# A change to a kernel

A Trainium2 kernel in raw Bass. Each change is traced through the code before it is run; then its result is given, and at the end why.

## The inputs

From the reference program:

~~~python
D_MODEL = 1024
BATCH = 1
SEQ = 512
DEPTH = 1
CHUNK = 64
Q_BLOCK = 128
POOL_WIDTH = D_MODEL // 2
POOL_WINDOWS = (2, 4, 8, 16)
N_POOL_GROUPS = len(POOL_WINDOWS)
POOL_GROUP = POOL_WIDTH // N_POOL_GROUPS
SB_HEAD_DIM = 64
SB_HEADS = (D_MODEL // 2) // SB_HEAD_DIM
SB_WIDTH = SB_HEADS * SB_HEAD_DIM
IN_WIDTH = POOL_WIDTH + 3 * SB_WIDTH
N_BRANCHES = 2
D_FF = 4 * D_MODEL
RMS_EPS = 1e-6
DEPTH_2 = 2
MIX_WIDTH = D_MODEL
MLA_HEADS = 8
MLA_NOPE_DIM = 64
MLA_ROPE_DIM = 32
MLA_V_DIM = 64
MLA_Q_LORA = 384
MLA_KV_LORA = 256
MLA_WIDTH = MLA_HEADS * MLA_V_DIM
ROPE_THETA = 10000.0
CONV_CH = MIX_WIDTH - MLA_WIDTH
CONV_GROUPS = 8
CONV_K = 31
IN_COLS = MLA_Q_LORA + MLA_KV_LORA + MLA_ROPE_DIM + 2 * CONV_CH
D_FF_2 = 2816
FFN_CONV_K = 3
EPS = 1e-6
_drawn_inputs = setup_inputs
def setup_inputs(seed=0):
    out = dict(first_inputs(seed))
    for name, value in second_inputs(seed + 1).items():
        if name != "x":
            out[name + "_2"] = value
    return out
def setup_inputs(seed=0):
    import zlib
    import numpy as np
    out = dict(_drawn_inputs(seed))
    spreads = {}
    factors = {'g_pre_mix': 2.958,
     'pool_scale': 4.649,
     'b_gate': 8.0,
     'g_post_mix': 3.762,
     'g_pre_mlp': 4.089,
     'g_post_mlp': 4.772,
     'g_mix_2': 8.0,
     'g_q_2': 8.0,
     'g_kv_2': 8.0,
     'b_dw_conv_2': 7.993,
     'g_conv_ln_2': 32.679,
     'b_conv_ln_2': 29.356,
     'g_ffn_2': 7.875,
     'b_dw_ffn_2': 8.0,
     'g_final_2': 7.784}
    for name, (base, spread) in spreads.items():
        noise = np.random.default_rng([zlib.crc32(name.encode()), seed]).standard_normal(out[name].shape)
        drawn = base * np.exp(spread * noise) if base else spread * noise
        out[name] = __import__('jax').numpy.asarray(drawn.astype(out[name].dtype))
    for name, factor in factors.items():
        out[name] = (out[name] * factor).astype(out[name].dtype)
    return out
~~~

## The kernel

This version passes the check below. Parts that the changes do not touch are left out, as marked.

~~~python
from contextlib import ExitStack
import concourse.bass as bass
from concourse import mybir
P = 128
D = 1024
S = 512
KT = D // P
FIRST_TURNED = 6
TT = S // P
# ... lines 10 to 15 stand in the diff
PAIRS = HALF // (2 * HEAD)
WINDOWS = (2, 4, 8, 16)
LEFT = 16
FF1 = 4096
F1T = FF1 // P
F1G = FF1 // CW
Q0 = (0, P, P, 3 * P)
L_OFF = (P + 6 * P, P + 3 * P, P, 0)
# ... lines 24 to 58 left out
C_PRE, C_PSC, C_BG, C_POST, C_PMLP, C_QMLP = 0, 8, 12, 28, 36, 44
N_ROWS1 = 52
L_MIX, L_GQ, L_GKV, L_BDW, L_GLN, L_BLN, L_FFN, L_BFF = 0, 8, 11, 13, 17, 21, 25, 33
L_LAST = 77
N_ROWS2 = L_LAST + len(LAST_TAPS) * (HALF // P)
L_TAP, L_FTAP = 128, 256
# ... lines 65 to 71 left out
N_OUT = N_PB1 + HT
N_UP = N_OUT + 2 * KT
# ... lines 74 to 142 left out
def two_blocks(nc, x, g_pre_mix, w_in, w_pool_mix, pool_scale, w_br_pool, w_br_sb, w_gate, b_gate,
# ... lines 144 to 146 left out
    with ExitStack() as ctx:
        def sb(name, shape, dt=F32):
            return ctx.enter_context(nc.sbuf_tensor(name, shape, dt))
        def sem(name):
            return ctx.enter_context(nc.semaphore(name))
# ... lines 152 to 168 left out
        x_t = sb("x_t", [P, KT, S])
        h_hi = sb("h_hi", [P, KT, S], F32R)
        h_lo = sb("h_lo", [P, KT, S], F32R)
        w_raw = sb("w_raw", [P, SLOTS, CW])
        w_hi = sb("w_hi", [P, SLOTS, CW], F32R)
        w_lo = sb("w_lo", [P, SLOTS, CW], F32R)
# ... lines 175 to 180 left out
        ones = sb("ones", [P, P])
        tri = sb("tri", [P, 2, P], F32R)
        cols1 = sb("cols1", [P, N_ROWS1])
# ... lines 184 to 189 left out
        sq = sb("sq", [P, 4, S])
        tri_f = sq[:, 3, 0:2 * P].rearrange("p (a n) -> p a n", a=2)
        ssum = sb("ssum", [P, S])
        var = sb("var", [P, S])
        rs0 = sb("rs0", [P, S])
        rs1 = sb("rs1", [P, S])
        rstd = sb("rstd", [P, 2, S])
        tok = sb("tok", [P, 8, TT])
        soft = sb("soft", [P, 4, 4])
        eps_col = sb("eps_col", [P, 1])
# ... lines 200 to 224 left out
        mixg = arena[:, 0:8, :]
        xinc = arena[:, 8:12, :]
        act1 = arena
        relu = sq
        x_sq = arena[:, 12:20, :]
# ... lines 230 to 255 left out
        trig_q = (arena[:, 4, :], rstd[:, 1, :])
# ... lines 257 to 259 left out
        pts = [arena[:, n, :] for n in range(4)] + [sq[:, n, :] for n in range(4)]
        kq_hi, kq_lo = ([[h[:, 2 * q + hd, :] for hd in range(2)] for q in range(2)] for h in (h_hi, h_lo))
        kk_hi, kk_lo = ([[h[:, 4 + 2 * q + hd, :] for hd in range(2)] for q in range(2)] for h in (h_hi, h_lo))
# ... lines 263 to 266 left out
        zp = arena_flat[:, 22 * S:22 * S + 4 * ZPAD].rearrange("p (j n) -> p j n", j=4)
        cz = arena[:, 27:31, :]
        y_out = arena[:, 8:16, :].rearrange("p (t a) n -> p t (a n)", t=TT)
        y_sq = arena[:, 18:26, :]
        gain_fin = arena[:, 30:32, :].rearrange("p a n -> p (a n)")
        bank_a = ctx.enter_context(nc.psum_tensor("bank_a", [P, 4, S], F32))
        bank_b = ctx.enter_context(nc.psum_tensor("bank_b", [P, 4, S], F32))
# ... lines 274 to 279 stand in the diff
        conv_banks = (bank_a[:, 0, :], bank_b[:, 3, :], bank_b[:, 1, :], bank_b[:, 1, :])
        def x_bank(f):
            return bank_a[:, f, :] if f < 4 else bank_b[:, f - 2, :] if f < FIRST_TURNED else bank_a[:, f - FIRST_TURNED, :]
        def q_bank(i, hd):
            return first_q_banks[hd] if i == 0 else next_q_banks[hd]
        def k_bank(i):
            return first_k_bank if i == 0 else next_k_bank
# ... lines 287 to 304 left out
        w_used = sem("w_used")
# ... lines 306 to 315 left out
        cols_out = sem("cols_out")
        sq_ready = sem("sq_ready")
        sq_added = sem("sq_added")
        stat_ready = sem("stat_ready")
        var_ready = sem("var_ready")
        ln_ready = sem("ln_ready")
        guess_ready = sem("guess_ready")
# ... lines 323 to 328 stand in the diff
        stage_round = sem("stage_round")
        stage_ready = sem("stage_ready")
        u_out = sem("u_out")
        v_out = sem("v_out")
        qk_out = sem("qk_out")
        vt_made = sem("vt_made")
        z_ready = sem("z_ready")
# ... lines 336 to 362 left out
        mix_out = sem("mix_out")
        xinc_ready = sem("xinc_ready")
        x_new = sem("x_new")
        x_new1 = sem("x_new1")
        xg_round = sem("xg_round")
        xg_ready = sem("xg_ready")
# ... lines 369 to 426 left out
        def _(sp_):
# ... lines 428 to 569 left out
            sp_.dma_start(gain_fin, g_final.rearrange("(a d) -> a d", a=1).broadcast_to((P, D))).then_inc(gain_land, 16)
# ... lines 571 to 577 left out
        def _(pool):
            steps = 0
            def made(ins):
# ... lines 581 to 599 left out
            def add_squares(count, before_sq, before_add, before_stat):
                for t in range(1, count):
                    pool.wait_ge(sq_ready, before_sq + t + 1)
                    if t == 1 and before_stat:
                        pool.wait_ge(stat_ready, before_stat)
                    if t > 1:
                        pool.wait_ge(sq_added, before_add + t - 1)
                    nc.gpsimd.tensor_tensor(ssum[:, :], sq[:, 0, :] if t == 1 else ssum[:, :], sq[:, t % 4, :],
                                            ALU.add).then_inc(sq_added, 1)
# ... lines 609 to 613 left out
            def pool_group(g):
# ... lines 615 to 620 left out
                src, d, turn = u_pad[:, g, :], 1, 0
                while d < w:
                    lo = LEFT - (w - 2 * d)
                    dst = wsum[:, turn % 2, :]
                    pstep(nc.gpsimd.tensor_tensor(dst[:, lo:LEFT + S], src[:, lo:LEFT + S], src[:, lo - d:LEFT + S - d],
                                                  ALU.add))
                    src, d, turn = dst, 2 * d, turn + 1
                pstep(nc.gpsimd.tensor_tensor(head16[:, 0:w], src[:, LEFT:LEFT + w], consts[:, 4:4 + w], ALU.mult))
                pstep(nc.gpsimd.tensor_tensor(pooled[:, g, 0:w], head16[:, 0:w], pooled[:, g, 0:w], ALU.subtract))
                dst = wsum[:, turn % 2, LEFT + w:LEFT + S]
                pstep(nc.gpsimd.tensor_scalar(dst, src[:, LEFT + w:LEFT + S], 1.0 / w, None, ALU.mult))
                nc.gpsimd.tensor_tensor(pooled[:, g, w:S], dst, pooled[:, g, w:S], ALU.subtract).then_inc(pool_ready, 1)
                pool.wait_ge(pool_ready, g + 1)
            pool.wait_ge(pos_land, 32)
            pool.wait_ge(pool_step, 1)
# ... lines 636 to 641 stand in the diff
                pool.wait_ge(sq_added, added0 + KT - 1)
                def diagonals(j):
                    for r in range(GROUPS):
                        if j > 0:
                            pool.wait_ge(diag_used, was[diag_used.name] + (j - 1) * GROUPS + r + 1)
                        c = L_TAP + r * (HALF // LANES) + j * SHIFTS
                        taps = cols_all[:, l, c:c + SHIFTS].unsqueeze(2).broadcast_to((P, SHIFTS, LANES))
# ... lines 649 to 652 left out
                add_squares(KVT, sq0 + KT, added0 + KT - 1, was["stat_ready"] + 1)
                add_squares(QT, sq0 + KT + KVT, added0 + KT + KVT - 2, was["stat_ready"] + 2)
# ... lines 655 to 657 left out
                pool.wait_ge(stat_ready, was["stat_ready"] + 4)
                add_squares(KT, sq0 + KT + KVT + QT + HT, added0 + KT + KVT + QT + HT - 4, was["stat_ready"] + 4)
        @block.scalar
        def _(act):
            def split1(n, i=0, per=0):
                s = n % SLOTS
                act.wait_ge(w_land[s], i * (16 * per // SLOTS) + landed1(n))
                if n >= SLOTS:
                    act.wait_ge(w_used, i * per + (n - SLOTS + 1))
                nc.scalar.activation(w_hi[:, s, :], w_raw[:, s, :], ACT.Copy).then_inc(w_round, 1)
            def rsqrt_guess(number):
                act.wait_ge(var_ready, number)
                nc.scalar.activation(rs0[:, :], var[:, :], ACT.Ln).then_inc(ln_ready, 1)
                act.wait_ge(ln_ready, number)
                nc.scalar.activation(rs1[:, :], rs0[:, :], ACT.Exp, scale=-0.5).then_inc(guess_ready, 1)
            def square(src, t, before_sq, before_add):
                if t >= 4:
                    act.wait_ge(sq_added, before_add + max(t - 4, 1))
                nc.scalar.activation(sq[:, t % 4, :], src, ACT.Square).then_inc(sq_ready, 1)
            def tokens_guess(number, c):
                act.wait_ge(tok_step, 5 * number + 2)
                nc.scalar.activation(tok[:, 3, c], tok[:, 2, c], ACT.Ln).then_inc(tok_guess, 1)
                act.wait_ge(tok_guess, 2 * number + 1)
                nc.scalar.activation(tok[:, 4, c], tok[:, 3, c], ACT.Exp, scale=-0.5).then_inc(tok_guess, 1)
# ... lines 682 to 688 left out
            def input_squares(t):
                act.wait_ge(x_land[t], 16)
                nc.scalar.activation(x_junk[t], x_in[t], ACT.Square, accum_out=tok[:, 0, t:t + 1]).then_inc(tok_sq, 1)
            def input_hi(f):
                act.wait_ge(xt_made, f + 1)
                nc.scalar.activation(h_hi[:, f, :], x_bank(f), ACT.Copy,
                                     scale=cols1[:, C_PRE + f:C_PRE + f + 1]).then_inc(h_round, 1)
            def input_copy(f):
                act.wait_ge(h_ready, f + 1)
                nc.scalar.activation(x_t[:, f, :], x_bank(f), ACT.Copy).then_inc(xt_out, 1)
# ... lines 699 to 711 left out
            nc.scalar.activation(tok[:, 3, :], tok[:, 2, :], ACT.Ln).then_inc(in_guess, 1)
            act.wait_ge(in_guess, 1)
            nc.scalar.activation(tok[:, 4, :], tok[:, 3, :], ACT.Exp, scale=-0.5).then_inc(in_guess, 1)
# ... lines 715 to 723 left out
            nc.scalar.activation(tri[:, :, :], tri_f, ACT.Copy).then_inc(tri_made, 1)
            def round_qk(i):
                for n, (dst, src) in enumerate(((q_hi[i % 2], q_f), (k_hi[i % 2], k_f))):
                    act.wait_ge(qk_out, 2 * i + n + 1)
                    nc.scalar.activation(dst, src, ACT.Copy).then_inc(stage_round, 1)
# ... lines 729 to 743 left out
            for g in range(STEPS + 1):
                m = g - 1
                ended = ended_in(g - 1) if g else [("uv", 0, 2)]
                if g == STEPS - 1:
                    act.wait_ge(pool_ready, HT)
                    for t in range(HT):
                        nc.scalar.activation(pool_hi[:, t, :], pooled[:, t, :], ACT.Copy).then_inc(pool_round, 1)
# ... lines 751 to 753 left out
                if g < STEPS:
# ... lines 755 to 758 left out
                    nc.scalar.activation(la[:, g % 2, 0:n], la[:, g % 2, 0:n], ACT.Exp, scale=-1.0).then_inc(soft_step, 1)
                    act.wait_ge(soft_step, 2 * g + 2)
                    nc.scalar.activation(la[:, g % 2, 0:n], la[:, g % 2, 0:n], ACT.Ln, bias=1.0).then_inc(soft_ready, 1)
                if g >= 1:
                    act.wait_ge(c_ready, m + 1)
                    nc.scalar.activation(at[:, m % 2, 0:z_size(m)], bank_a[:, m % 2, 0:z_size(m)], ACT.Exp).then_inc(attn_exp, 1)
                if g < STEPS:
                    off = L_OFF[3 - g % 4]
                    act.wait_ge(sp_step, 2 * g + 2)
                    nc.scalar.activation(l_hi[:, g // 4 % 2, off:off + n], sp[:, g % 2, 0:n], ACT.Copy).then_inc(l_round, 1)
                if g >= 1:
# ... lines 770 to 772 left out
                    nc.scalar.activation(at_hi[:, m % 2, 0:z_size(m)], at[:, m % 2, 0:z_size(m)], ACT.Copy).then_inc(attn_round, 1)
# ... lines 774 to 784 left out
            def round_o(t):
                act.wait_ge(o_out, 2 * t + 2)
                nc.scalar.activation(o_hi[:, t, :], o_f[:, t, :], ACT.Copy).then_inc(o_round, 1)
# ... lines 788 to 794 left out
            def sigmoid_gates(q):
                for t in range(4 * q, 4 * q + 4):
                    nc.scalar.activation(gates[:, t, :], gates[:, t, :], ACT.Sigmoid,
                                         bias=cols1[:, C_BG + t:C_BG + t + 1]).then_inc(gate_ready, 1)
            split1(N_SB0 + HT - 1)
            act.wait_ge(w_used, N_MIX + 1)
            for g in range(HT):
                nc.scalar.activation(h_hi[:, HT + g, :], bank_b[:, g, :], ACT.Copy,
                                     scale=cols1[:, C_PSC + g:C_PSC + g + 1]).then_inc(y_round, 1)
# ... lines 804 to 813 left out
            def merge_hi(half):
                for j in range(4):
                    act.wait_ge(merge_ready, 4 * half + j + 1)
                    nc.scalar.activation(h_hi[:, 4 * half + j, :], merged[:, j % 2, :], ACT.Copy).then_inc(merge_round, 1)
# ... lines 818 to 822 left out
            for k in range(HT):
                split1(N_OUT + k)
            act.wait_ge(w_used, N_PB1 + HT)
            merge_hi(1)
            for k in range(N_OUT + SLOTS, N_OUT + KT + SLOTS):
                split1(k)
            nc.scalar.preload_act_table_set(LN_EXP)
            def x_square(f):
                nc.scalar.activation(x_sq[:, f, :], x_t[:, f, :], ACT.Square).then_inc(sq_ready, 1)
# ... lines 832 to 838 stand in the diff
            def post_guess(number):
                act.wait_ge(stat_ready, number)
                if number == 1:
                    act.wait_ge(eps_set, 1)
                nc.scalar.activation(rs0[:, :], bank_a[:, 0, :], ACT.Ln, scale=1.0 / D, bias=eps_col[:, :]).then_inc(ln_ready, 1)
                act.wait_ge(ln_ready, number)
                nc.scalar.activation(rs1[:, :], rs0[:, :], ACT.Exp, scale=-0.5).then_inc(guess_ready, 1)
# ... lines 846 to 859 stand in the diff
            def up1_out(g, i=0, gper=0):
                set_ = sets[g % 2]
                act.wait_ge(w_used, i * (gper * KT) + (N_UP + g * KT + KT))
                for j in range(4):
                    t = 4 * g + j
                    if t >= 4:
                        act.wait_ge(a_ready, i * (4 * gper) + (t - 3))
                    nc.scalar.activation(relu[:, j, :], set_[:, j, :], ACT.Relu).then_inc(relu_out, 1)
                split1(N_UP + SLOTS + (1 + g) * KT, i, gper * KT)
                for j in range(4):
                    t = 4 * g + j
                    act.wait_ge(relu_out, i * (4 * gper) + (t + 1))
                    nc.scalar.activation(relu[:, j, :], relu[:, j, :], ACT.Square).then_inc(relu_sq, 1)
                for k in range(1, 4):
                    split1(N_UP + SLOTS + (1 + g) * KT + k, i, gper * KT)
            for k in range(4, KT):
                split1(N_UP + SLOTS + k)
# ... lines 877 to 883 left out
            def act_split(acts, k, first=0, i=0):
                act.wait_ge(a_ready, i * 4 + (first + k + 1))
                nc.scalar.activation(as_hi[:, k % 4, :], acts[:, i * 4 + k, :], ACT.Copy).then_inc(as_round, 1)
# ... lines 887 to 899 left out
            def split_layer(l, n, i=0, per=0):
                s, c = (first_chunk(l) + n) % SLOTS, width2(n)
                act.wait_ge(w_land[s], i * (16 * pieces2(n) * per // SLOTS) + landed2(l, n))
                act.wait_ge(w_used, i * per + (first_chunk(l) + n - SLOTS + 1))
                nc.scalar.activation(w_hi[:, s, 0:c], w_raw[:, s, 0:c], ACT.Copy).then_inc(w_round, 1)
# ... lines 905 to 911 left out
            for l in range(DEPTH2):
# ... lines 913 to 916 left out
                for f in range(KT):
                    if l == 0:
                        act.wait_ge(x_new1, KT + f + 1)
                    else:
                        act.wait_ge(x_new, was["x_new"] - KT + f + 1)
                    nc.scalar.activation(h_hi[:, f, :], x_t[:, f, :], ACT.Copy,
                                         scale=cols_all[:, l, L_MIX + f:L_MIX + f + 1]).then_inc(xg_round, 1)
# ... lines 924 to 972 left out
                def base(j):
# ... lines 974 to 976 left out
                    nc.scalar.activation(conv_part[j % 2], conv_banks[j], ACT.Identity,
                                         bias=cols_all[:, l, L_BDW + j:L_BDW + j + 1]).then_inc(conv_out, 1)
                act.wait_ge(w_used, was[w_used.name] + M_Q + KT)
                for t in range(QT):
                    nc.scalar.activation(lat_hi[:, t, :], bank_b[:, t, :], ACT.Copy,
                                         scale=cols_all[:, l, L_GQ + t:L_GQ + t + 1]).then_inc(lat_round, 1)
# ... lines 983 to 1015 left out
                for g in range(BLOCKS + TURN_LAG + 1):
                    i, m = g // (2 * TT), g % (2 * TT)
                    n = g - EXP_LAG
                    if 0 <= n < BLOCKS:
# ... lines 1020 to 1023 left out
                        nc.scalar.activation(prob[:, b, :], s_banks[n % 2], ACT.Exp,
                                             bias=soft[:, 1, b:b + 1], accum_out=soft[:, 2, b:b + 1]).then_inc(p_exp, 1)
# ... lines 1026 to 1061 left out
                for j in range(HT):
# ... lines 1063 to 1065 left out
                    nc.scalar.activation(un[:, j, :], conv[:, j, :], ACT.Silu, scale=cols_all[:, l, L_GLN + j:L_GLN + j + 1],
                                         bias=cols_all[:, l, L_BLN + j:L_BLN + j + 1]).then_inc(silu_ready, 1)
# ... lines 1068 to 1073 left out
                def input_hi(turn):
                    f = UP_ORDER[turn]
                    act.wait_ge(x_new, was["x_new"] + turn + 1)
                    nc.scalar.activation(h_hi[:, f, :], x_t[:, f, :], ACT.Copy,
                                         scale=cols_all[:, l, L_FFN + f:L_FFN + f + 1]).then_inc(xg_round, 1)
# ... lines 1079 to 1092 left out
                def mid_and_silu(g, i=0, gper=0):
                    if g:
                        act.wait_ge(a_ready, was[a_ready.name] + i * (2 * gper) + 2 * g)
                    for j in range(4):
                        tile = i * (2 * gper) + (2 * g + j % 2 + F2T * (j // 2))
                        act.wait_ge(z_out, was[z_out.name] + i * (4 * gper) + (4 * g + j + 1))
                        nc.scalar.activation(cz[:, j, :], zp[:, j, 1:1 + S], ACT.Identity,
                                             scale=cols_all[:, l, bass.ds(tile + (L_FTAP + 2 * F2T), 1)],
                                             bias=cols_all[:, l, bass.ds(tile + L_BFF, 1)]).then_inc(z_mid, 1)
# ... lines 1102 to 1147 left out
        def _(dve):
            def tt(out_, a, b, op):
                return nc.vector.tensor_tensor(out_, a, b, op)
            def stt(out_, a, s, b, op0, op1):
                return nc.vector.scalar_tensor_tensor(out=out_, in0=a, scalar=s, in1=b, op0=op0, op1=op1)
            def rest(out_, full, hi):
                return tt(out_, full, hi.bitcast(F32), ALU.subtract)
            def split_lo(n, c=CW, i=0, per=0):
                s = n % SLOTS
                dve.wait_ge(w_round, i * per + (n + 1))
                rest(w_lo[:, s, 0:c], w_raw[:, s, 0:c], w_hi[:, s, 0:c]).then_inc(w_split, 1)
            def rstd_of(number, bank, slot, width=D, beside=None):
                if beside is not None:
                    beside()
                    dve.wait_ge(ln_ready, number)
                dve.wait_ge(stat_ready, number)
                nc.vector.tensor_scalar(var[:, :], bank, 1.0 / width, EPS, ALU.mult, ALU.add).then_inc(var_ready, 1)
                dve.wait_ge(guess_ready, number)
                tt(rs0[:, :], rs1[:, :], rs1[:, :], ALU.mult).then_inc(newton, 1)
                dve.wait_ge(newton, 2 * number - 1)
                stt(rs0[:, :], rs0[:, :], -0.5, var[:, :], ALU.mult, ALU.mult).then_inc(newton, 1)
                dve.wait_ge(newton, 2 * number)
                stt(rstd[:, slot, :], rs0[:, :], 1.5, rs1[:, :], ALU.add, ALU.mult).then_inc(rstd_ready, 1)
# ... lines 1171 to 1182 left out
            def add_square(t, before_sq, before_add, before_stat, wide_ring=False):
                if t == 0:
                    return
                ring = x_sq if wide_ring else sq
                at_ = t if wide_ring else t % 4
                dve.wait_ge(sq_ready, before_sq + t + 1)
                if t == 1 and before_stat:
                    dve.wait_ge(stat_ready, before_stat)
                if t > 1:
                    dve.wait_ge(sq_added, before_add + t - 1)
                tt(ssum[:, :], ring[:, 0, :] if t == 1 else ssum[:, :], ring[:, at_, :], ALU.add).then_inc(sq_added, 1)
# ... lines 1194 to 1364 left out
            for g in range(HT):
                dve.wait_ge(y_round, g + 1)
                stt(h_lo[:, HT + g, :], bank_b[:, g, :], cols1[:, C_PSC + g:C_PSC + g + 1],
                    h_hi[:, HT + g, :].bitcast(F32), ALU.mult, ALU.subtract).then_inc(y_ready, 1)
# ... lines 1369 to 1378 left out
            def attention_gated(half):
                dve.wait_ge(w_used, (N_SB0, N_SB1)[half] + HT)
                for j in range(4):
                    dve.wait_ge(gate_ready, (0, 8)[half] + j + 1)
                    tt(t_sb[:, j, :], bank_a[:, j, :], gates[:, 8 + 4 * half + j, :], ALU.mult).then_inc(sb_out, 1)
            def merge(half):
                dve.wait_ge(w_used, (N_PB0, N_PB1)[half] + HT)
                for j in range(5):
                    if j < 4:
                        dve.wait_ge(gate_ready, (4, 12)[half] + j + 1)
                        tt(t_pb[:, j % 2, :], bank_b[:, j, :], gates[:, 4 * half + j, :], ALU.mult).then_inc(pb_out, 1)
                    if j >= 1:
                        dve.wait_ge(merge_round, 4 * half + j)
                        rest(h_lo[:, 4 * half + j - 1, :], merged[:, (j - 1) % 2, :],
                             h_hi[:, 4 * half + j - 1, :]).then_inc(merge_split, 1)
                    if j < 4:
                        dve.wait_ge(pb_out, 4 * half + j + 1)
                        dve.wait_ge(sb_out, 4 * half + j + 1)
                        tt(merged[:, j % 2, :], t_pb[:, j % 2, :], t_sb[:, j, :], ALU.add).then_inc(merge_ready, 1)
# ... lines 1398 to 1412 left out
            def post_out(f, col):
                nc.vector.tensor_scalar(mixg[:, f, :], bank_a[:, f, :], cols1[:, col + f:col + f + 1],
                                        None, ALU.mult).then_inc(mix_out, 1)
            def x_update(slot, turn, gains, col, squares, beside=None):
                def xinc_of(f):
                    if f < 4:
                        dve.wait_ge(mix_out, 4 * turn + f + 1)
                        tt(xinc[:, f % 4, :], mixg[:, f, :], rstd[:, slot, :], ALU.mult).then_inc(xinc_ready, 1)
                    else:
                        stt(xinc[:, f % 4, :], bank_b[:, f % 4, :], cols1[:, col + f:col + f + 1], rstd[:, slot, :],
                            ALU.mult, ALU.mult).then_inc(xinc_ready, 1)
                xinc_of(0)
                for f in range(KT):
                    dve.wait_ge(xinc_ready, turn * KT + f + 1)
                    tt(x_t[:, f, :], x_t[:, f, :], xinc[:, f % 4, :], ALU.add).then_inc(x_new1, 1)
                    if f + 1 < KT:
                        xinc_of(f + 1)
                    if 2 <= f < 4:
                        add_square(f - 1, *squares, True)
                    dve.wait_ge(xg_round, turn * KT + f + 1)
                    stt(h_lo[:, f, :], x_t[:, f, :], gains[:, f:f + 1],
                        h_hi[:, f, :].bitcast(F32), ALU.mult, ALU.subtract).then_inc(xg_ready, 1)
                    beside(f)
                for t in range(3, KT):
                    add_square(t, *squares, True)
            for f in range(4):
                dve.wait_ge(sq_ready, f + 1)
                add_square(f, 0, 0, 0)
# ... lines 1441 to 1456 stand in the diff
                    t = 4 * g + j
                    if j == 1:
                        split_lo(N_UP + SLOTS + (1 + g) * KT, CW, i, gper * KT)
                    dve.wait_ge(relu_sq, i * (4 * gper) + (t + 1))
                    tt(act1[:, i * (4 * gper) + t, :], relu[:, j, :], r2, ALU.mult).then_inc(a_ready, 1)
                for k in range(1, 4):
                    split_lo(N_UP + SLOTS + (1 + g) * KT + k, CW, i, gper * KT)
            for k in range(4, KT):
                split_lo(N_UP + SLOTS + k)
            rstd_of(2, bank_b[:, 3, :], 0)
            dve.wait_ge(rstd_ready, 2)
            tt(r2, rstd[:, 0, :], rstd[:, 0, :], ALU.mult).then_inc(r2_ready, 1)
# ... lines 1469 to 1503 left out
            dve.wait_ge(rstd_ready, 3)
# ... lines 1505 to 1513 left out
            for l in range(DEPTH2):
                was = before(l)
                m0, sq0, added0, norm0 = first_chunk(l), was["sq_ready"], was["sq_added"], was["var_ready"]
                def input_lo(f, number, col):
                    dve.wait_ge(xg_round, was["xg_round"] + number)
                    stt(h_lo[:, f, :], x_t[:, f, :], cols_all[:, l, col + f:col + f + 1], h_hi[:, f, :].bitcast(F32),
                        ALU.mult, ALU.subtract).then_inc(xg_ready, 1)
                def x_add(f, set_):
                    tt(x_t[:, f, :], x_t[:, f, :], set_[:, f % 4, :], ALU.add).then_inc(x_new, 1)
                if l > 0:
                    dve.wait_ge(w_used, m0 - 2)
                    for f in range(KT + 1):
                        if f == 4:
# ... lines 1527 to 1529 left out
                            dve.wait_ge(w_used, m0)
# ... lines 1531 to 1731 left out
                def ffn_tiles(g, i=0, gper=0):
# ... lines 1733 to 1738 left out
                    for tap, done in ((0, z_tap), (2, z_conv)):
                        for j in range(4):
# ... lines 1741 to 1743 left out
                            stt(cz[:, j, :], zp[:, j, tap:tap + S],
                                cols_all[:, l, bass.ds(tile + (L_FTAP + tap * 2 * F2T), 1)], cz[:, j, :],
                                ALU.mult, ALU.add).then_inc(done, 1)
# ... lines 1747 to 1757 left out
                dve.wait_ge(rstd_ready, norm0 + 5)
# ... lines 1759 to 1796 left out
        def _(pe):
            def use(n, i=0, per=0):
                pe.wait_ge(w_split, i * per + (n + 1))
                return n % SLOTS
            def mm3(out_, a_hi, a_lo, b_hi, b_lo, start, stop, loose=False):
                nc.tensor.matmul(out_, a_hi, b_hi, start=start, stop=False, skip_group_check=loose)
                nc.tensor.matmul(out_, a_hi, b_lo, start=False, stop=False, skip_group_check=loose)
                return nc.tensor.matmul(out_, a_lo, b_hi, start=False, stop=stop, skip_group_check=loose)
            def wide(set_, s, b_hi, b_lo, start, stop, tiles=4, late=None):
                order = list(range(tiles))
                if late is not None:
                    order.remove(late[0])
                    order.append(late[0])
                for j in order:
                    if late is not None and j == late[0]:
                        pe.wait_ge(late[1], late[2])
                    c = slice(j * P, j * P + P)
                    last = mm3(set_[:, j, :], w_hi[:, s, c], w_lo[:, s, c], b_hi, b_lo, start, stop)
                last.then_inc(w_used, 1)
            def total(bank, added):
                pe.wait_ge(sq_added, added)
                nc.tensor.matmul(bank, ones[:, :], ssum[:, :], start=True, stop=True).then_inc(stat_ready, 1)
            def total_squares(before_sq, before_add, before_mix, last_first):
                def of_sum(start):
                    pe.wait_ge(sq_added, before_add + KT - 2)
                    return nc.tensor.matmul(bank_a[:, 0, :], ones[:, :], ssum[:, :], start=start, stop=not start)
                def of_last(start):
                    pe.wait_ge(sq_ready, before_sq + KT)
                    return nc.tensor.matmul(bank_a[:, 0, :], ones[:, :], sq[:, 3, :], start=start, stop=not start)
                pe.wait_ge(mix_out, before_mix + 1)
                if last_first:
                    of_last(True)
                    of_sum(False).then_inc(stat_ready, 1)
# ... lines 1830 to 1835 stand in the diff
                    c = slice(j * P, j * P + P)
                    for k in range(2):
                        last = mm3(bank_b[:, j, :], w_hi[:, two[k], c], w_lo[:, two[k], c], b_hi[k], b_lo[k], False, k == 1)
                        if j == 3:
                            last.then_inc(w_used, 1)
                    if j < 3:
                        last.then_inc(post_made, 1)
# ... lines 1843 to 1858 left out
            def fill(n):
# ... lines 1860 to 1880 left out
                last.then_inc(w_used, 1)
# ... lines 1882 to 1921 left out
            for n in range(AHEAD - 1):
# ... lines 1923 to 1929 left out
                if n == 2:
                    pe.wait_ge(xt_out, 3)
                    pe.wait_ge(diag_in, TT)
                    nc.tensor.matmul(bank_a[:, 2, :], ones[:, :], rstd_diag, start=True, stop=True).then_inc(spread_in, 1)
# ... lines 1934 to 1955 left out
            last.then_inc(w_used, 1)
# ... lines 1957 to 1959 left out
            for k in range(HT):
# ... lines 1961 to 1975 left out
                wide(bank_a, s, o_hi[:, k, :], o_lo[:, k, :], k == 0, k == HT - 1,
                     late=(3, o_out, 2 * PAIRS) if k == 0 else None)
            pe.wait_ge(cols_out, 1 + 3 * DEPTH2)
            for k in range(HT):
                s = use(N_PB0 + k)
                wide(bank_b, s, h_hi[:, HT + k, :], h_lo[:, HT + k, :], k == 0, k == HT - 1)
            pe.wait_ge(sb_out, 4)
            for k in range(HT):
                s = use(N_SB1 + k)
                wide(bank_a, s, o_hi[:, k, :], o_lo[:, k, :], k == 0, k == HT - 1)
            pe.wait_ge(pb_out, 4)
            for k in range(HT):
                s = use(N_PB1 + k)
                wide(bank_b, s, h_hi[:, HT + k, :], h_lo[:, HT + k, :], k == 0, k == HT - 1)
            for half, branch_out in enumerate((sb_out, pb_out)):
                pe.wait_ge(branch_out, 8)
# ... lines 1992 to 2011 stand in the diff
                pe.wait_ge(relu_out, i * 8 + 4)
                up1(bank_a, 2, i, 2)
                pe.wait_ge(relu_out, i * 8 + 8)
            up1(bank_b, F1G - 1)
            def down_pair(n, p, first, last, as_before, i=0):
                for c in range(2 if last and n == N_DOWN else 4):
                    k, half = pair_of(c)
                    s = use(n + 4 * p + c, i, 8)
                    pe.wait_ge(as_ready, i * 4 + (as_before + 2 * p + k + 1))
                    wide(sets[half], s, as_hi[:, (2 * p + k) % 4, :], as_lo[:, (2 * p + k) % 4, :],
                         first and k == 0, last and k == 1)
                if last and n == N_DOWN:
                    last_two(N_END1 - 2, [as_hi[:, (2 * p + k) % 4, :] for k in range(2)], [as_lo[:, (2 * p + k) % 4, :] for k in range(2)])
            def down_all(n, pairs, as_before, out_of_set, emptied):
                pe.wait_ge(out_of_set, emptied)
                s = use(n)
# ... lines 2028 to 2046 left out
            def token_chunk(half, s, k):
                for t in range(TT):
                    last = token_tile(t, half, s, k)
                last.then_inc(w_used, 1)
# ... lines 2051 to 2087 left out
            for l in range(DEPTH2):
                was = before(l)
                m0, added0, norm0 = first_chunk(l), was["sq_added"], was["var_ready"]
                def project(set_, n0, tiles, late=None):
                    for k in range(KT):
                        s = use(m0 + n0 + k)
                        pe.wait_ge(xg_ready, was[xg_ready.name] + k + 1)
# ... lines 2095 to 2302 left out
~~~

## The check

Each version is built for the chip and then run in the instruction-level simulator with its race detector on. The run must end, and the outputs must be finite and agree with the reference within bounds. A version can fail by a data race, a semaphore race, a deadlock, NaN or inf, wrong values, a read of memory that it has not written, or a refusal by the build. The simulator fills memory that was never written with NaN and refuses most reads of bytes that still belong to an earlier tile. The race detector takes semaphore waits and drains, with what follows from them, as order. Queue order serves between TensorE's matmuls and transposes, except in the row-tile case below; on another engine it does not order a compute instruction's write after an earlier compute instruction's read, whatever the distance. It also counts as data races, when nothing orders them, two engines on one PSUM bank and 32-partition quadrant, reads included; two matmuls from different row tiles of one tiling mode into one bank and quadrant; and two Pool instructions in which different Q7 cores both read or both write the same 16 partitions, the cores being counted from each operand's start partition. A wait on an engine's compute instruction covers its earlier compute instructions. Most reads of SBUF or PSUM bytes last written under another tensor's name are refused, padding included.

## Change 1, to the kernel above

~~~diff
--- before.py
+++ after.py
@@ -10,6 +10,7 @@
 EPS = 1e-6
 SLOTS = 4
 CW = 512
+FRONT, BACK = slice(0, S // 2), slice(S // 2, S)
 HALF = D // 2
 HT = HALF // P
 HEAD = 64
@@ -274,6 +275,7 @@
         sets = (bank_a, bank_b)
         def y_bank(t, half):
             return sets[half][:, t, :]
+        mix_parts_b = bank_b[:, :, :].rearrange("p (h a) n -> p h (a n)", h=2).rearrange("p h (j n) -> p h j n", j=4)
         s_banks = (bank_a[:, 2, :], bank_a[:, 3, :])
         first_q_banks, first_k_bank = (bank_b[:, 1, :], bank_b[:, 2, :]), bank_b[:, 0, :]
         next_q_banks, next_k_bank = (bank_b[:, 3, :], bank_b[:, 2, :]), bank_b[:, 2, :]
@@ -323,6 +325,19 @@
         newton = sem("newton")
         rstd_ready = sem("rstd_ready")
         post_made = sem("post_made")
+        front_made = sem("front_made")
+        front_sq = sem("front_sq")
+        front_added = sem("front_added")
+        front_stat = sem("front_stat")
+        front_ln = sem("front_ln")
+        front_guess = sem("front_guess")
+        front_var = sem("front_var")
+        front_newton = sem("front_newton")
+        front_rstd = sem("front_rstd")
+        front_inc = sem("front_inc")
+        front_new = sem("front_new")
+        front_round = sem("front_round")
+        front_ready = sem("front_ready")
         eps_set = sem("eps_set")
         h_round = sem("h_round")
         h_ready = sem("h_ready")
@@ -636,6 +651,12 @@
             for g in range(HT):
                 pool.wait_ge(u_out, g + 1)
                 pool_group(g)
+            pool.wait_ge(stat_ready, 1)
+            for t in range(1, 4):
+                pool.wait_ge(sq_ready, KT + t + 1)
+                pool.wait_ge(sq_added, KT - 1 + t - 1)
+                nc.gpsimd.tensor_tensor(ssum[:, :], x_sq[:, 0, :] if t == 1 else ssum[:, :], x_sq[:, t, :],
+                                        ALU.add).then_inc(sq_added, 1)
             for l in range(DEPTH2):
                 was = before(l)
                 sq0, added0 = was["sq_ready"], was["sq_added"]
@@ -832,7 +853,7 @@
             def post_squares(tiles, number, last_chunk, before_sq, before_add):
                 for f in tiles:
                     if f >= 4 and f < KT - 1:
-                        act.wait_ge(post_made, 3 * number + f - 3)
+                        act.wait_ge(post_made, number + f - 3)
                     else:
                         act.wait_ge(w_used, last_chunk + 1)
                     square(sets[f // 4][:, f % 4, :], f, before_sq, before_add)
@@ -846,14 +867,47 @@
             post_squares(range(4), 0, N_OUT + KT - 1, 0, 0)
             for k in range(N_OUT + KT + SLOTS, N_UP + 2):
                 split1(k)
-            post_squares(range(4, KT), 0, N_UP - 1, 0, 0)
+            def stat_bank(c):
+                return bank_a[:, 0 if c == FRONT else 1, c]
+            def ln_of(c, made):
+                nc.scalar.activation(rs0[:, c], stat_bank(c), ACT.Ln, scale=1.0 / D, bias=eps_col[:, :]).then_inc(made, 1)
+            def guess_of(c, made):
+                nc.scalar.activation(rs1[:, c], rs0[:, c], ACT.Exp, scale=-0.5).then_inc(made, 1)
+            def var_of(c, made):
+                nc.scalar.activation(var[:, c], stat_bank(c), ACT.Identity, scale=1.0 / D, bias=eps_col[:, :]).then_inc(made, 1)
+            def round_new(f, c, new, made):
+                act.wait_ge(new, f + 1)
+                nc.scalar.activation(h_hi[:, f, c], x_t[:, f, c], ACT.Copy,
+                                     scale=cols1[:, C_PMLP + f:C_PMLP + f + 1]).then_inc(made, 1)
+            act.wait_ge(sq_added, 3)
+            for a in range(2):
+                act.wait_ge(front_made, a + 1)
+                nc.scalar.activation(sq[:, a, :], bank_b[:, a, :], ACT.Square).then_inc(front_sq, 1)
+            act.wait_ge(front_stat, 1)
+            act.wait_ge(eps_set, 1)
+            ln_of(FRONT, front_ln)
+            act.wait_ge(front_ln, 1)
+            guess_of(FRONT, front_guess)
+            var_of(FRONT, front_var)
+            act.wait_ge(post_made, 1)
+            nc.scalar.activation(sq[:, 2, :], bank_b[:, 2, :], ACT.Square).then_inc(sq_ready, 2)
+            act.wait_ge(w_used, N_UP)
+            nc.scalar.activation(sq[:, 3, :], bank_b[:, 3, :], ACT.Square).then_inc(sq_ready, 2)
+            round_new(0, FRONT, front_new, front_round)
+            act.wait_ge(stat_ready, 1)
+            ln_of(BACK, ln_ready)
+            act.wait_ge(ln_ready, 1)
+            guess_of(BACK, guess_ready)
+            var_of(BACK, var_ready)
+            round_new(1, FRONT, front_new, front_round)
             split1(N_UP + 2)
-            post_guess(1)
             split1(N_UP + 3)
-            for f in range(KT):
-                act.wait_ge(x_new1, f + 1)
-                nc.scalar.activation(h_hi[:, f, :], x_t[:, f, :], ACT.Copy,
-                                     scale=cols1[:, C_PMLP + f:C_PMLP + f + 1]).then_inc(xg_round, 1)
+            for f in range(2):
+                round_new(f, BACK, x_new1, xg_round)
+            for f in range(2):
+                x_square(f)
+            for f in range(2, KT):
+                round_new(f, slice(0, S), x_new1, xg_round)
                 if 3 <= f < KT - 1:
                     split1(N_UP + f + 1)
                 x_square(f)
@@ -1441,16 +1495,69 @@
                 post_out(f, C_POST)
             for n in range(N_OUT + KT + SLOTS, N_UP + 2):
                 split_lo(n)
-            for f in range(4, KT - 1):
-                add_square(f, 0, 0, 0)
-            rstd_of(1, bank_a[:, 0, :], 1, D, lambda: split_lo(N_UP + 2))
+            def add_front(f):
+                dve.wait_ge(front_sq, 1)
+                if f == 4:
+                    dve.wait_ge(sq_added, 3)
+                else:
+                    dve.wait_ge(front_added, f - 4)
+                tt(ssum[:, FRONT], ssum[:, FRONT], sq[:, 0, FRONT if f == 4 else BACK], ALU.add).then_inc(front_added, 1)
+            def inc_new(f, c, made):
+                if f < 4:
+                    tt(xinc[:, f % 4, c], mixg[:, f, c], rstd[:, 1, c], ALU.mult).then_inc(made, 1)
+                else:
+                    stt(xinc[:, f % 4, :].rearrange("p (h n) -> p h n", h=2), mix_parts_b[:, :, f - 4, :],
+                        cols1[:, C_POST + f:C_POST + f + 1], rstd[:, 1, :].rearrange("p (h n) -> p h n", h=2),
+                        ALU.mult, ALU.mult).then_inc(made, 1)
+            def add_new(f, c, inc, made):
+                dve.wait_ge(inc, f + 1)
+                tt(x_t[:, f, c], x_t[:, f, c], xinc[:, f % 4, c], ALU.add).then_inc(made, 1)
+            def lo_new(f, c, rounded, made):
+                dve.wait_ge(rounded, f + 1)
+                stt(h_lo[:, f, c], x_t[:, f, c], cols1[:, C_PMLP + f:C_PMLP + f + 1],
+                    h_hi[:, f, c].bitcast(F32), ALU.mult, ALU.subtract).then_inc(made, 1)
+            for f in range(4, 6):
+                add_front(f)
+            dve.wait_ge(front_guess, 1)
+            tt(rs0[:, FRONT], rs1[:, FRONT], rs1[:, FRONT], ALU.mult).then_inc(front_newton, 1)
+            dve.wait_ge(front_newton, 1)
+            dve.wait_ge(front_var, 1)
+            stt(rs0[:, FRONT], rs0[:, FRONT], -0.5, var[:, FRONT], ALU.mult, ALU.mult).then_inc(front_newton, 1)
+            dve.wait_ge(front_newton, 2)
+            stt(rstd[:, 1, FRONT], rs0[:, FRONT], 1.5, rs1[:, FRONT], ALU.add, ALU.mult).then_inc(front_rstd, 1)
+            dve.wait_ge(mix_out, 4)
+            dve.wait_ge(front_rstd, 1)
+            inc_new(0, FRONT, front_inc)
+            add_new(0, FRONT, front_inc, front_new)
+            inc_new(1, FRONT, front_inc)
+            lo_new(0, FRONT, front_round, front_ready)
+            add_new(1, FRONT, front_inc, front_new)
+            dve.wait_ge(guess_ready, 1)
+            tt(rs0[:, BACK], rs1[:, BACK], rs1[:, BACK], ALU.mult).then_inc(newton, 1)
+            dve.wait_ge(newton, 1)
+            dve.wait_ge(var_ready, 1)
+            stt(rs0[:, BACK], rs0[:, BACK], -0.5, var[:, BACK], ALU.mult, ALU.mult).then_inc(newton, 1)
+            lo_new(1, FRONT, front_round, front_ready)
+            dve.wait_ge(newton, 2)
+            stt(rstd[:, 1, BACK], rs0[:, BACK], 1.5, rs1[:, BACK], ALU.add, ALU.mult).then_inc(rstd_ready, 1)
             dve.wait_ge(rstd_ready, 1)
-            def up_split(e):
-                if e == 1:
-                    split_lo(N_UP + 3)
-                elif 3 <= e < KT - 1:
-                    split_lo(N_UP + e + 1)
-            x_update(1, 0, cols1[:, C_PMLP:C_PMLP + KT], C_POST, (KT, KT - 1, 1), up_split)
+            inc_new(0, BACK, xinc_ready)
+            add_new(0, BACK, xinc_ready, x_new1)
+            inc_new(1, BACK, xinc_ready)
+            lo_new(0, BACK, xg_round, xg_ready)
+            add_new(1, BACK, xinc_ready, x_new1)
+            inc_new(2, slice(0, S), xinc_ready)
+            lo_new(1, BACK, xg_round, xg_ready)
+            split_lo(N_UP + 2)
+            for f in range(2, KT):
+                add_new(f, slice(0, S), xinc_ready, x_new1)
+                if f + 1 < KT:
+                    inc_new(f + 1, slice(0, S), xinc_ready)
+                lo_new(f, slice(0, S), xg_round, xg_ready)
+                if f < KT - 1:
+                    split_lo(N_UP + f + 1)
+            for t in range(4, KT):
+                add_square(t, KT, KT - 1, 1, True)
             r2 = rstd[:, 1, :]
             def up1_act(g, i=0, gper=0):
                 for j in range(4):
@@ -1830,6 +1937,54 @@
                 else:
                     of_sum(True).then_inc(sq_added, 1)
                     of_last(False).then_inc(stat_ready, 1)
+            def up_part(s, k, c):
+                for j in (0, 2, 3, 1):
+                    if k == 0 and j == 1 and c == FRONT:
+                        pe.wait_ge(ln_ready, 1)
+                        pe.wait_ge(var_ready, 1)
+                    r = slice(j * P, j * P + P)
+                    last = mm3(bank_a[:, j, c], w_hi[:, s, r], w_lo[:, s, r], h_hi[:, k, c], h_lo[:, k, c], k == 0 and c == FRONT,
+                               k == KT - 1, True)
+                return last
+            def mix_part(chunks, j, c):
+                r = slice(j * P, j * P + P)
+                for k in chunks:
+                    s = (N_OUT + KT + k) % SLOTS
+                    last = mm3(mix_parts_b[:, 0 if c == FRONT else 1, j, :], w_hi[:, s, r], w_lo[:, s, r], h_hi[:, k, c], h_lo[:, k, c],
+                               k == 0 and j % 2 == 0, k == KT - 1, True)
+                    if k >= KT - 2 and j == 3 and c == BACK:
+                        last.then_inc(w_used, 1)
+                return last
+            def mix_end():
+                def of_squares(src, c, start, stop):
+                    return nc.tensor.matmul(bank_a[:, 0 if c == FRONT else 1, c], ones[:, :], src, start=start, stop=stop)
+                two = range(KT - 2, KT)
+                use(N_UP - 1)
+                mix_part(two, 0, FRONT)
+                mix_part(two, 1, FRONT).then_inc(front_made, 1)
+                mix_part(two, 2, FRONT)
+                mix_part(two, 3, FRONT).then_inc(front_made, 1)
+                mix_part(two, 0, BACK)
+                pe.wait_ge(mix_out, 1)
+                pe.wait_ge(front_added, 2)
+                of_squares(ssum[:, FRONT], FRONT, True, False)
+                pe.wait_ge(front_sq, 2)
+                of_squares(sq[:, 1, FRONT], FRONT, False, False)
+                of_squares(sq[:, 1, BACK], FRONT, False, True).then_inc(front_stat, 1)
+                mix_part(two, 1, BACK).then_inc(post_made, 1)
+                mix_part(two, 2, BACK)
+                mix_part(two, 3, BACK)
+                pe.wait_ge(mix_out, 2)
+                pe.wait_ge(sq_added, 3)
+                of_squares(ssum[:, BACK], BACK, True, False).then_inc(sq_added, 1)
+                for a in range(2):
+                    pe.wait_ge(sq_ready, 6 + 2 * a)
+                    for c in (FRONT, BACK):
+                        last = of_squares(sq[:, 2 + a, c], BACK, False, a == 1 and c == BACK)
+                        if a == 1 and c == BACK:
+                            last.then_inc(stat_ready, 1)
+                        else:
+                            last.then_inc(sq_added, 1)
             def last_two(n, b_hi, b_lo):
                 two = [use(n), use(n + 1)]
                 for j in range(4):
@@ -1992,20 +2147,38 @@
                 for k in range(KT - 2 * half):
                     s = use(N_OUT + half * KT + k)
                     pe.wait_ge(merge_split, k + 1)
-                    wide(sets[half], s, h_hi[:, k, :], h_lo[:, k, :], k == 0, k == KT - 1)
-            last_two(N_UP - 2, [h_hi[:, k, :] for k in (KT - 2, KT - 1)],
-                     [h_lo[:, k, :] for k in (KT - 2, KT - 1)])
-            total_squares(0, 0, 0, False)
+                    if half == 0:
+                        wide(bank_a, s, h_hi[:, k, :], h_lo[:, k, :], k == 0, k == KT - 1)
+                    else:
+                        for j in range(4):
+                            mix_part([k], j, FRONT)
+                        for j in range(4):
+                            last = mix_part([k], j, BACK)
+                        last.then_inc(w_used, 1)
+            mix_end()
+            def up1_parts():
+                use(N_UP + 1)
+                pe.wait_ge(mix_out, 4)
+                pe.wait_ge(front_ln, 1)
+                pe.wait_ge(front_var, 1)
+                for k in range(2):
+                    pe.wait_ge(front_ready, k + 1)
+                    up_part((N_UP + k) % SLOTS, k, FRONT)
+                for k in range(2):
+                    pe.wait_ge(xg_ready, k + 1)
+                    up_part((N_UP + k) % SLOTS, k, BACK).then_inc(w_used, 1)
+                for k in range(2, KT):
+                    s = use(N_UP + k)
+                    pe.wait_ge(xg_ready, k + 1)
+                    up_part(s, k, FRONT)
+                    up_part(s, k, BACK).then_inc(w_used, 1)
             def up1(set_, g, i=0, gper=0, late=None):
                 for k in range(KT):
                     s = use(N_UP + g * KT + k, i, gper * KT)
                     if g == 0:
                         pe.wait_ge(xg_ready, k + 1)
                     wide(set_, s, h_hi[:, k, :], h_lo[:, k, :], k == 0, k == KT - 1, late=late if k == 0 else None)
-            pe.wait_ge(var_ready, 1)
-            pe.wait_ge(ln_ready, 1)
-            pe.wait_ge(mix_out, 4)
-            up1(bank_a, 0)
+            up1_parts()
             total(bank_b[:, 3, :], 2 * (KT - 1))
             with pe.Fori(0, F1G // 2 - 1) as i:
                 up1(bank_b, 1, i, 2, (3, var_ready, 2))
~~~

### Trace

1. Hunks in order.
 - `FRONT, BACK` halve the 512 columns.
 - `mix_parts_b` is a new view of `bank_b`.
 - Thirteen `front_*` semaphores are added.
 - Pool takes three adds over `x_sq` into `ssum`.
 - `post_squares` now counts `post_made` from `number`.
 - ACT: the first post-norm is split into halves, over `sq`, `rs0`, `rs1`, `var`, `bank_a` 0 and 1, `h_hi`.
 - DVE: the same split, over `ssum`, `rstd[:, 1]`, `xinc`, `x_t`, `h_lo`.
 - PE: `up_part`, `mix_part`, `mix_end` are added.
 - PE: the second half of the mix and the first up group run in halves.

2. View. `(h a)` with h=2 puts FRONT in banks 0,1 and BACK in banks 2,3, each as four 256-column parts. FRONT j=0,1 share bank 0 and j=2,3 bank 1; BACK uses banks 2 and 3 likewise. Every 256-column output stays in one bank.

3. Do two groups in one bank clear each other? `mix_part` starts on `k == 0 and j % 2 == 0`. At k=0, j=0 clears bank 0 and writes columns 0-255; j=1 follows without start, finds clear bits, overwrites, then adds. The Trainium skill's PSUM page allows this: `first_mm` only on the first group of a bank, with disjoint columns. k=1..7 never start. `up_part` starts only for `k == 0 and c == FRONT`; BACK at k=0 comes later, overwrites 256-511, and no later start hits the bank. `loose=True` is passed in both. Sound.

4. `w_used`. k=0..5 increment after BACK. In `mix_end`, `mix_part(two, 3, BACK)` increments for k=6 and k=7. The total reaches N_UP as with `last_two`. `use(N_UP - 1)` covers both slots; split N_UP+1 needs only `w_used` N_UP-2, reached at k=5, so no cycle. k=6,7 of `merge_split` were waited in the half-0 loop.

5. Squares. `front_made` 1 follows FRONT j=1, so bank 0 is complete: tiles 4 and 5, front columns. ACT squares it into `sq[:, 0]` after `sq_added` 3, which covers DVE's reads of all four old `sq` slots. PE is then on banks 1 and 2. `front_made` 2 gives bank 1; `post_made` 1 follows BACK j=1, bank 2; `w_used` N_UP covers bank 3. No bank meets two engines.

6. Front sum. `add_front(4)` and `(5)` add both halves of `sq[:, 0]` to `ssum[:, FRONT]`, chained by `front_added`. PE waits `front_added` 2 and `front_sq` 2, then sums `ssum` FRONT and both halves of `sq[:, 1]` into `bank_a[:, 0, FRONT]`: eight tiles. Bank 0's old readers are done: `mix_out` 1 for DVE, and `front_sq` covers ACT's earlier squares.

7. Back sum. It goes to bank 1, gated by `mix_out` 2. `sq_ready` runs 4, 6, 8 with increments of 2, matching `6 + 2 * a`. Is an increment of 2 legal on an engine instruction? The skill's overview says compute semaphores increment by 1; nothing printed shows a refusal, and the counter meets each wait exactly. It remains a small build risk. `sq_added`: 3 from DVE, then PE adds 1+2+1, making 7, the former count. `stat_ready` is 1.

8. Race on `sq_added` between DVE, PE and Pool? PE's first increment follows its own wait for 3 and `front_added` 2, after ACT's and DVE's waits for 3. Pool waits `stat_ready` 1, which covers PE's earlier increments, then 7, 8, 9, giving 10. DVE's `add_square(4, 8, 7, 1, True)` waits 10; t=7 gives 14, as `total(..., 2 * (KT - 1))` needs. Each increment is ordered.

9. Statistic banks against the up group. ACT reads bank 0 in `ln_of` and `var_of`; PE waits `front_ln` and `front_var` before j=0. Bank 1 is read for BACK; j runs 0,2,3,1 and j=1 waits `ln_ready` and `var_ready`. `mix_out` 4 covers DVE's banks 2,3. No `PSUM_COLLISION` arises.

10. Newton. DVE overwrites `rs0` FRONT after `front_guess`, which covers ACT's read of it; later steps wait `front_newton` 1, 2 and `front_var`. BACK uses `newton` 1, 2 and `var_ready`. Shared counts end at newton 2, var 1, ln 1, guess 1, rstd 1, as norm 2 expects. The removed `post_guess(1)` waits reappear as `stat_ready`, `eps_set` and `ln_ready`.

11. `h_hi` reuse. Could `round_new(0, FRONT)` overwrite data that the mix still reads? ACT waited `w_used` N_UP just before; DVE's `lo_new` follows through `front_round`. That hazard is closed.

12. `xinc` ring. `inc_new(4)` rewrites slot 0, read by both `add_new(0, ...)`. DVE's queue does not order this write after the reads. At f=3 the preceding `lo_new(2)` waited `xg_round` 3, whose ACT instruction waited `x_new1` 3, covering both. Later trips repeat it.

13. `inc_new` for f≥4 has a [P,2,256] output, one PSUM input and one SBUF input, all matching. f=4 reads banks 0 and 2, whose ACT squares finished before `sq_ready` 8 and hence before `rstd_ready`. PE's later `bank_b` writes follow `xg_ready` 8.

14. Progress.
 - ACT rounds 0 FRONT after DVE's `front_new` 1; DVE then waits `front_round` 1, adds tile 1, waits `guess_ready`; ACT supplies it after `stat_ready`, then rounds 1 FRONT.
 - BACK tiles 0 and 1 alternate the same way.
 - ACT splits N_UP+2, +3 early and +4..+7 at f=3..6; DVE splits +2 before the loop and +3..+7 at f=2..6.
 - Split N_UP+7 needs `w_used` N_UP+4, so PE k=3 and `xg_ready` 4, already given by `lo_new(3)`. No cycle.

15. Counts at the end: `xinc_ready`, `x_new1`, `xg_round`, `xg_ready` are 2+6=8, as `x_update` turn 1 expects. `post_made` is 1 instead of 3; the second `post_squares` waits 2,3,4, matching `number + f - 3`. Lines 1469-1503 are left out, so other waits on it cannot be seen.

16. Reuse of `sq` by `relu`: ACT has waited `stat_ready` 1 and `front_stat`, so PE's and DVE's reads are over. `x_sq` tiles read by Pool are rewritten as `act1` after DVE waited `sq_added` 10.

17. Weighing. No data race, cycle or wrong sum was found. The riskiest new access is PE's `bank_a[:, 1]` write against ACT's BACK statistic read, closed by `pe.wait_ge(var_ready, 1)` after `ln_ready`. The increment of 2 and the unseen lines leave some doubt. The forecast is a pass.

Verdict before the run: it passes the check (chance of passing: 83 in 100).

### Result

The version passed the check. It also gave the right result on a Trainium2 chip.

## Why change 1 passed

A near version deadlocked:

~~~text
DeadlockException: Deadlock detected!
simulate(): machine quiescent with 17 timeline(s) still parked — deadlock:
  Core 0: PL waits for DVE, DVE waits for PL.
  The program has branches, so an instruction said to be still to come may never run.
  Core 0: PL is stuck at I-1275 (TensorTensor, kernel.py:658): sq_added (Sem137) is 6 and must be >= 7. DVE I-5856 (TensorTen
~~~

From that version to this one:

~~~diff
--- before.py
+++ after.py
@@ -1977,5 +1977,5 @@
                 pe.wait_ge(mix_out, 2)
                 pe.wait_ge(sq_added, 3)
-                of_squares(ssum[:, BACK], BACK, True, False)
+                of_squares(ssum[:, BACK], BACK, True, False).then_inc(sq_added, 1)
                 for a in range(2):
                     pe.wait_ge(sq_ready, 6 + 2 * a)
~~~

The easiest thing to break was the count on `sq_added`. DVE's first three adds bring it to 3. In `mix_end`, PE then sums the back half without DVE. Its `ssum` matmul ends with `.then_inc(sq_added, 1)`, and the loop over `a` adds two at `a == 0` and one at `a == 1`, because the last matmul raises `stat_ready` instead. That makes 3 + 1 + 2 + 1 = 7.

Pool's new loop waits for `KT - 1 + t - 1`, which is 7 at `t == 1`. Its three adds bring 10, the value `add_square(4, KT, KT - 1, 1, True)` waits for. DVE's four adds then reach 14, the value in `total(bank_b[:, 3, :], 2 * (KT - 1))`.

The near version differs only by that one missing `.then_inc(sq_added, 1)`. Its count stops at 6, and the message says so: PL is stuck at I-1275, "`sq_added` (Sem137) is 6 and must be >= 7". DVE waits for PL, likely at the wait for 10; the message is cut off there.

The rule comes from the code: work moved between engines must leave the shared semaphore at the total that later waits assume.

The trace in hindsight. The forecast was right. Steps 7 and 8 decided it: step 7's "making 7, the former count", then in step 8 Pool's 7, 8, 9 "giving 10", then 14. These recount correctly, and the near version's message shows 6 against 7 with one increment gone. The result settles step 7's doubt: a `then_inc(sq_ready, 2)` on ACT builds, runs in the simulator and gave the right result on the chip. Step 15's account of the second `post_squares` (waits 2, 3, 4) and of other `post_made` waits rested partly on left-out lines.

To carry over. When a partial sum moves to another engine but keeps its counting semaphore, add up every increment, including those on instructions that now only stand in for removed work, and compare the total with each later absolute wait.
